# A change to a kernel

A Trainium2 kernel in raw Bass. Each change is traced through the code before it is run; then its result is given, and at the end why.

## The inputs

From the reference program:

~~~python
D_MODEL = 1024
BATCH = 1
SEQ = 512
DEPTH = 1
Q_BLOCK = 128
EPS = 1e-6
MLA_HEADS = 8
MLA_Q_LORA = 384
MLA_KV_LORA = 256
MLA_NOPE = 128
MLA_ROPE = 64
MLA_V = 128
ROPE_BASE = 10000.0
DSA_HEADS = 8
DSA_HEAD_DIM = 128
IDX_HEADS = 8
IDX_DIM = 64
DSA_TOPK_MAX = 256
NSA_HEADS = 8
NSA_GROUPS = 2
NSA_HEAD_DIM = 128
CMP_STRIDE = 16
CMP_LEN = 2 * CMP_STRIDE
CMP_HIDDEN = 256
SEL_BLOCK = 64
SEL_COUNT = 16
WINDOW = 512
REL_BUCKETS = 32
REL_MAX_DIST = 128
REL_HEADS = DSA_HEADS + NSA_HEADS
MEM_LEN = 256
CROSS_HEADS = 4
CROSS_HEAD_DIM = D_MODEL // CROSS_HEADS
D_FF = 4 * D_MODEL
N_BRANCH = 3
BRANCH_WIDTH = D_MODEL
NORM_PRE_MIX, NORM_POST_MIX, NORM_PRE_CROSS, NORM_MEM, NORM_POST_CROSS, NORM_PRE_MLP, NORM_POST_MLP = 0, 1, 2, 3, 4, 5, 6
N_NORMS = 7
D_IN = sum(IN_WIDTHS)
kernel_name = 'hybrid_mla_dsa_nsa_gated_block'
_drawn_inputs = setup_inputs
def setup_inputs(seed: int = 0) -> dict:
    key = jax.random.key(seed)
    ks = jax.random.split(key, 20)
    f32 = jnp.float32
    def nrm(k, shape):
        return jax.random.normal(k, shape, f32)
    def w(k, shape, fan_in):
        return nrm(k, shape) * fan_in ** -0.5
    dk = NSA_HEAD_DIM
    return {
        'x': nrm(ks[0], (BATCH, SEQ, D_MODEL)),
        'mem': nrm(ks[1], (BATCH, MEM_LEN, D_MODEL)),
        'positions': jnp.tile(jnp.arange(SEQ, dtype=jnp.int32)[None, :], (BATCH, 1)),
        'rel_bias': 0.5 * nrm(ks[2], (REL_BUCKETS, REL_HEADS)),
        'norm_gains': 1.0 + 0.05 * nrm(ks[3], (DEPTH, N_NORMS, D_MODEL)),
        'w_in': w(ks[4], (DEPTH, D_MODEL, D_IN), D_MODEL),
        'mla_q_norm': 1.0 + 0.05 * nrm(ks[5], (DEPTH, MLA_Q_LORA)),
        'mla_kv_norm': 1.0 + 0.05 * nrm(ks[6], (DEPTH, MLA_KV_LORA)),
        'mla_w_uq': w(ks[7], (DEPTH, MLA_Q_LORA, MLA_HEADS * (MLA_NOPE + MLA_ROPE)), MLA_Q_LORA),
        'mla_w_ukv': w(ks[8], (DEPTH, MLA_KV_LORA, MLA_HEADS * (MLA_NOPE + MLA_V)), MLA_KV_LORA),
        'nsa_cmp_pos': 0.5 * nrm(ks[9], (DEPTH, 2, CMP_LEN, dk)),
        'nsa_cmp_w1': w(ks[10], (DEPTH, 2, CMP_LEN * dk, CMP_HIDDEN), CMP_LEN * dk),
        'nsa_cmp_w2': w(ks[11], (DEPTH, 2, CMP_HIDDEN, dk), CMP_HIDDEN),
        'w_branch': w(ks[12], (DEPTH, N_BRANCH, BRANCH_WIDTH, D_MODEL), BRANCH_WIDTH),
        'w_out': w(ks[13], (DEPTH, D_MODEL, D_MODEL), D_MODEL),
        'cross_wq': w(ks[14], (DEPTH, D_MODEL, D_MODEL), D_MODEL),
        'cross_wkv': w(ks[15], (DEPTH, D_MODEL, 2 * D_MODEL), D_MODEL),
        'cross_wo': w(ks[16], (DEPTH, D_MODEL, D_MODEL), D_MODEL),
        'mlp_w1': w(ks[17], (DEPTH, D_MODEL, D_FF), D_MODEL),
        'mlp_w2': w(ks[18], (DEPTH, D_FF, D_MODEL), D_FF),
    }
def setup_inputs(seed=0):
    import zlib
    import numpy as np
    out = dict(_drawn_inputs(seed))
    spreads = {}
    factors = {'mla_q_norm': 3.792, 'mla_kv_norm': 2.708}
    for name, (base, spread) in spreads.items():
        noise = np.random.default_rng([zlib.crc32(name.encode()), seed]).standard_normal(out[name].shape)
        drawn = base * np.exp(spread * noise) if base else spread * noise
        out[name] = __import__('jax').numpy.asarray(drawn.astype(out[name].dtype))
    for name, factor in factors.items():
        out[name] = (out[name] * factor).astype(out[name].dtype)
    return out
~~~

## The kernel

This version passes the check below. Parts that the changes do not touch are left out, as marked.

~~~python
from contextlib import ExitStack
import numpy as np
import concourse.bass as bass
import concourse.mybir as mybir
F32 = mybir.dt.float32
F32R = mybir.dt.float32r
I32 = mybir.dt.int32
ALU = mybir.AluOpType
ACT = mybir.ActivationFunctionType
AX = mybir.AxisListType.X
P = 128
T = 512
NT = T // P
D = 1024
KD = D // P
# ... lines 16 to 26 left out
SW = 256
GROUPS = D // SW
# ... lines 29 to 54 left out
def layer(nc, a, out):
# ... lines 56 to 58 left out
    def at(name, shape, kb, dt=F32):
        return nc.alloc_sbuf_tensor_at(name, shape, dt, offset=base + int(kb * KB))
    def sem(name):
        return ctx.enter_context(nc.semaphore(name))
    with ctx:
# ... lines 64 to 121 left out
        gainPost = [at("gain_post0", [P, D], 172), at("gain_post1", [P, D], 180), at("gain_post2", [P, D], 72)]
        gainPre = [at("gain_pre0", [P, D], 176), at("gain_pre1", [P, D], 172)]
        squareJunk = at("square_junk", [P, D], 202)
        scaled = at("y_scaled", [P, NT, T], 64)
# ... lines 126 to 132 left out
        probX = at("cross_probs", [P, NT, MEM], 132)
        probXT = at("cross_probsT", [P, 2, T], 136)
        coH = at("cross_out_high", [P, KD, T], 140, F32R)
# ... lines 136 to 143 stand in the diff
        spareRaw = [at(f"down_raw{i}", [P, KD, SW], 176 + 8 * i) for i in range(3)]
        XA = at("residual_rows_again", [P, NT, D], 48)
        ident = at("ident", [P, P], 206)
# ... lines 147 to 161 left out
        eps = small[:, 279:280]
        spare = small[:, 280:281]
# ... lines 164 to 169 left out
        rowRoot = [small[:, 85 + 4 * j:89 + 4 * j] for j in range(3)]
        rowRstd = [small[:, 97 + 4 * j:101 + 4 * j] for j in range(3)]
# ... lines 172 to 176 left out
        SS = ps("score", [P, 2, T])
        S = [SS[:, 0, :], SS[:, 1, :]]
# ... lines 179 to 191 left out
        def wide(tile, k, c):
            return flat(tile)[:, 0:k * c].rearrange("p (k c) -> p k c", c=c)
# ... lines 194 to 196 left out
        def rows(name, *i):
            w = a[name][0]
            for j in i:
                w = w[j]
            return w.rearrange("(k p) c -> p k c", p=P)
        slabs, slab_at = [], {}
        def slab(name, pieces):
            slab_at[name] = len(slabs)
            slabs.append(pieces)
# ... lines 206 to 217 left out
        def merge_slabs(b, after=lambda name, n: None):
# ... lines 219 to 253 left out
        def row_slab(name, w, n, kk, k0=0):
            slab(name, [(w[:, k0 + 4 * kk:k0 + 4 * kk + 4, n * T:(n + 1) * T], lambda t: wide(t, 4, T))])
# ... lines 256 to 260 left out
        for n in range(2):
            for kk in range(2):
                row_slab(("cv", n, kk), rows("cross_wkv")[:, :, D:2 * D], n, kk)
        for n in range(GROUPS):
            slab(("cq", n), square_slab(rows("cross_wq"), n * SW, (n + 1) * SW))
        for kk in range(2):
            for n in range(2):
                row_slab(("co", n, kk), rows("cross_wo"), n, kk)
        FIRST_UP = len(slabs)
        SEGMENTS, FORMS = 4, 7
# ... lines 271 to 282 stand in the diff
            counts[s % 2] += 16 * len(pieces)
            landed.append(counts[s % 2])
        upRaw = [raw[FIRST_UP % 2], raw[1 - FIRST_UP % 2]]
        w2 = rows("mlp_w2")
        def quarter(g, k, n):
            return w2[:, 8 * g + k:8 * g + 8:2, n * T:(n + 1) * T]
        raw_place = {s: raw[s % 2] for s in range(FIRST_UP)}
# ... lines 290 to 309 stand in the diff
            return [(dst[:, k:k + step, :], src[:, k:k + step, :]) for k in range(0, KD, step)]
        def split_pieces(s, dst, src):
            if s == slab_at["lat", 2]:
                return [(dst[:, :, 0:P + 32], src[:, :, 0:P + 32])]
            if s == slab_at["krik",]:
                return [(dst[:, :, 0:P], src[:, :, 0:P])]
# ... lines 316 to 323 left out
        product_at, takers, ready_at, used_at = {}, [], {}, {}
        events = [0]
        def part(s):
            events[0] += 1
            used_at[s] = events[0]
        def product(name, taker, s=None):
            product_at[name] = len(takers)
            takers.append(taker)
            part(s)
            ready_at[name] = events[0]
# ... lines 334 to 363 left out
        def merge_products(b, after=lambda name, n: None):
# ... lines 365 to 402 left out
        for pair in range(2):
            for kk, n in ((0, 0), (0, 1), (1, 0), (1, 1)) if pair == 0 else ((0, 0), (1, 0), (0, 1), (1, 1)):
                if kk == 0:
                    part(slab_at["co", n, 0])
                else:
                    for t in (2 * pair, 2 * pair + 1):
                        product(("co", n, t), "V", slab_at["co", n, 1])
# ... lines 410 to 426 stand in the diff
        def split_low(s):
            return heldL[held[s]] if s in held else wl[s % 2]
        place_free = {s: used_at[s - 2] for s in range(2, SLABS)}
        place_free[slab_at["co", 0, 0]] = ready_at["cv", 1]
        place_free[slab_at["co", 0, 1]] = used_at[slab_at["cq", 2]]
        place_free[slab_at["co", 1, 1]] = ready_at["cq", 3]
        place_free[slab_at["up", 1]] = used_at[slab_at["co", 1, 0]]
        def row_bank(name, n, t):
            g = product_at[(*name, 0, 0)]
            return G[(g + (n if name == ("co",) else t // 2)) % 2][:, t % 2, :]
# ... lines 437 to 444 stand in the diff
        NSA_TILES = 4 * NT + 2
        def tile_order(unit):
            return range(NT - 1, -1, -1) if unit % 2 else range(NT)
# ... lines 448 to 464 left out
        low_ready = sem("slab_low_ready")
        product_ready = sem("product_ready")
        taken = {"A": sem("product_taken_by_act"), "V": sem("product_taken_by_dve")}
# ... lines 468 to 520 left out
        row_squared = [sem(f"row_squares{j}") for j in range(3)]
        row_summed = [sem(f"row_sums{j}") for j in range(3)]
        row_rooted = [sem(f"row_roots{j}") for j in range(3)]
# ... lines 524 to 530 left out
        first_scaled = sem("first_halves_scaled")
        last_scaled = sem("last_halves_scaled")
        row_inverse = sem("row_inverse")
        out_ready = sem("out_rows_ready")
# ... lines 535 to 544 left out
        up_squared = sem("up_squared")
        up_high = sem("up_high_ready")
        up_ready = sem("up_ready")
        up_relu_done = sem("up_relu_done")
        up_summed = sem("up_sums_ready")
        up_loaded = [sem("up_slab_loaded0"), sem("up_slab_loaded1")]
        quarter_loaded = [sem(f"down_quarter_loaded{i}") for i in range(3)]
        quarter_added = [sem(f"down_quarter_added{i}") for i in range(3)]
        form_copied = sem("form_products_copied")
        form_taken = sem("form_products_taken")
        sums_joined = sem("down_sums_joined")
        spilled = sem("residual_rows_spilled")
        x3_loaded = sem("residual_rows_loaded")
        out_written = sem("out_written")
        source_ready = {s: (loaded[s % 2], landed[s]) for s in range(FIRST_UP)}
# ... lines 560 to 573 stand in the diff
        def out_row(w):
            return w[0].rearrange("(t p) d -> p t d", p=P)
        @block.sync
        def _(sp):
            def load_rows(t):
                sp.dma_start(xN[:, t, :], out_row(a["x"])[:, t, :]).then_inc(s_x[t], 16)
            def load(s):
                if s >= 2:
                    sp.wait_ge(low_ready, split_at[s - 2])
                for src, view in slabs[s]:
                    sp.dma_start(view(raw[s % 2]), src).then_inc(loaded[s % 2], 16)
            first, second = half_pieces(0, raw[0], slabs[0][0][0])
            load_rows(0)
            sp.dma_start(*first).then_inc(s_first, 16)
            load_rows(1)
            sp.dma_start(*second).then_inc(loaded[0], 16)
            for t in range(2, NT):
                load_rows(t)
            sp.dma_start(gainRows[0:56, :], a["norm_gains"][0].rearrange("n (k p) -> (n k) p", p=P)).then_inc(s_setup, 16)
            sp.dma_start(gainRows[56:59, :], a["mla_q_norm"][0].rearrange("(k p) -> k p", p=P)).then_inc(s_setup, 16)
            sp.dma_start(gainRows[59:61, :], a["mla_kv_norm"][0].rearrange("(k p) -> k p", p=P)).then_inc(s_setup, 16)
            sp.dma_start(posRows[:, :], a["nsa_cmp_pos"][0].rearrange("n l d -> (n l) d")).then_inc(s_setup, 16)
            sp.dma_start(tab[:, :], a["rel_bias"]).then_inc(s_setup, 16)
            sp.dma_start(onehot[:, :], a["c_onehot"]).then_inc(s_setup, 16)
            load(1)
            sp.dma_start(turn, a["c_turn"]).then_inc(s_pos, 16)
            sp.dma_start(posI[:, :], a["positions"][0].partition_broadcast(P)).then_inc(s_pos, 16)
            sp.dma_start(strip0[:, :], a["c_strip"]).then_inc(s_strip0, 16)
            for s in range(2, slab_at["cw", 0, 0]):
                load(s)
            sp.wait_ge(attended_taken, 16)
            sp.dma_start(cmpW2[:, :, :, :].rearrange("p n k d -> p (n k) d"),
                         a["nsa_cmp_w2"][0].rearrange("n (k p) d -> p (n k) d", p=P)).then_inc(cmp2_loaded, 16)
            sp.dma_start(late[:, :, :], a["c_late"]).then_inc(cmp2_loaded, 16)
            for s in range(slab_at["cw", 0, 0], FIRST_UP):
                load(s)
            def split_done(name):
                sp.wait_ge(low_ready, split_at[slab_at[name]])
            def load_up(u):
# ... lines 613 to 632 stand in the diff
                    load_up(4 * g + 2)
                else:
                    sp.wait_ge(low_ready, split_at[FIRST_UP - 2])
                    load_up(0)
                    sp.wait_ge(low_ready, split_at[FIRST_UP - 1])
                    load_up(1)
                    split_done(("up", 0))
# ... lines 640 to 642 left out
                    sp.wait_ge(hrow_ready[1], NT)
                    sp.dma_start(kept, XN[:, :, :]).then_inc(spilled, 16)
                    sp.wait_ge(spilled, 16)
                    for j in range(3):
                        load_quarter(spareRaw[j], g, *((0, 0), (0, 1), (1, 1))[j], quarter_loaded[j])
                if g:
# ... lines 649 to 660 stand in the diff
                for n in (1, 0):
                    sp.wait_ge(out_ready, 2 * t + 2 - n)
                    sp.dma_start(out_row(out)[:, t, n * T:(n + 1) * T], XA[:, t, n * T:(n + 1) * T]).then_inc(out_written, 16)
            sp.wait_ge(out_written, 16 * 2 * NT)
        @block.tensor
        def _(pe):
            def free(g):
                if g >= 2:
                    pe.wait_ge(taken[takers[g - 2]], taken_count[g - 2])
            def slab_half(s, half):
                pe.wait_ge(low_ready, split_at[s] - pieces_of[s] + 1 + half)
# ... lines 672 to 770 left out
            def index_pair():
                for half in range(2):
                    n = index_next[0]
                    i, h = 1 + n // 8, n % 8
                    rows = slice(64 * half, 64 * half + 64)
# ... lines 776 to 1036 left out
            def free_tile(name, n, t):
                g = product_at[(*name, n - 1, t)] if n else product_at[(*name, 0, 0)] - 2 + t // 2
                pe.wait_ge(taken[takers[g]], taken_count[g])
            def rows_tile(s, name, n, t, act, a0, first, last):
                high, low = wide(split_high(s), 4, T), wide(split_low(s), 4, T)
                c = slice(t * P, (t + 1) * P)
                if t == 0:
                    slab_half(s, 0)
                for k in range(4):
                    if t == 0 and k == 2 and s in halved:
                        slab_half(s, 1)
                    if name == ("co",) and t < 2:
                        pe.wait_ge(catt_taken, a0 + k + 1)
                    mm = blocks3(row_bank(name, n, t), (act[0][:, a0 + k, c], act[1][:, a0 + k, c]), (high[:, k, :], low[:, k, :]),
                                 first and k == 0, last and k == 3)
                return mm
# ... lines 1053 to 1171 left out
            def up_half(n, half, at_chunk=None):
# ... lines 1173 to 1176 left out
                pe.wait_ge(taken["V"], taken_count[product_at["co", n, NT - 1]])
                return t_mode(slab_at["up", n], dst, both, KD, act, at_chunk)
            pe.wait_ge(hlow[1], 2)
            up_half(0, 0)
            turn_hidden_rows(1, 2)
            up_half(1, 0, lambda k: turn_hidden_rows(1, 3) if k == KD - 4 else None)
# ... lines 1183 to 1189 stand in the diff
                if i % 3 == 2:
                    pe.wait_ge(taken["A"], taken_count[product_at["up", 4 * g + 2]])
                m = FORMS * g + (i - 3 if i >= 3 else (-1, -3, -2)[i])
                if i >= 3 and g == 0:
                    pe.wait_ge(form_copied, m + 1)
                elif i < 3 and g == 1:
# ... lines 1196 to 1201 stand in the diff
                c = slice(t * P, (t + 1) * P)
                for q in pairs:
                    if q == 0 and t == 0:
                        form_free(g, i)
                    if t == 0 and q * pieces_of[s] % 4 == 0:
                        slab_half(s, q * pieces_of[s] // 4)
                    if t == 0 and i in (0, 2):
# ... lines 1209 to 1215 stand in the diff
                    free(product_at["up", u])
                    if g and u == 4 * g:
                        if g == 1:
                            pe.wait_ge(form_copied, FORMS - 1)
# ... lines 1220 to 1247 stand in the diff
            def ready(name):
                act.wait_ge(product_ready, ready_at[name])
            def copy(dst, src, scale=1.0):
                return nc.scalar.activation(dst, src, ACT.Copy, scale=scale)
            def high(s):
                if s >= SLABS:
                    return
                act.wait_ge(*source_ready[s])
                if s >= 2:
                    act.wait_ge(product_ready, place_free[s])
                if s in halved:
                    for dst, src in half_pieces(s, split_high(s), raw_place[s]):
                        copy(dst, src).then_inc(high_ready, 1)
                    return
                for dst, src in split_pieces(s, split_high(s), raw_place[s]):
                    ins = copy(dst, src)
                ins.then_inc(high_ready, 1)
            def bank(name):
                return G[product_at[name] % 2]
            def root(tile):
                nc.scalar.activation(tile, tile, ACT.Sqrt).then_inc(root_done, 1)
# ... lines 1269 to 1273 left out
            def x_high(t):
                ready(("x", t))
                copy(hTH[:, :, t * P:(t + 1) * P], XB[t][:, :, :].rearrange("p b (k c) -> p (b k) c", c=P)).then_inc(hidden_high, 1)
# ... lines 1277 to 1350 left out
            def turned_begin(heads, m):
                rows = [t for _, tiles in heads for t in tiles]
# ... lines 1353 to 1403 left out
            def merge(b, tiles, first_tile):
                heads = [(8 * b + 6 + h, tiles) for h in range(2)]
                turned_begin(heads, first_tile)
                for n in range(GROUPS):
# ... lines 1408 to 1410 left out
                    if n or b:
                        last = product_at["bp", b, n - 1] if n else product_at["bp", b - 1, GROUPS - 1]
# ... lines 1413 to 1511 left out
            def row_square(j, n, t, src):
                u = squares[j]
                squares[j] += 1
                if u >= 2:
                    act.wait_ge(row_squared[j], u - 1)
                nc.scalar.activation(squareJunk[:, u % 2 * T:(u % 2 + 1) * T], src, ACT.Square,
                                     accum_out=rowSquares[j][:, 4 * n + t:4 * n + t + 1]).then_inc(row_squared[j], 1)
# ... lines 1519 to 1521 left out
            def row_root(j, t):
                act.wait_ge(row_summed[j], t + 1)
                r = rowRoot[j][:, t:t + 1]
                nc.scalar.activation(r, r, ACT.Sqrt, bias=eps, scale=1.0 / D).then_inc(row_rooted[j], 1)
# ... lines 1526 to 1628 left out
            row_root(1, 3)
            pre_root(1, 3)
            for t in range(2, NT):
                hidden_tile_high(1, t)
# ... lines 1633 to 1639 stand in the diff
                t = h1[:, u % 2, :, :]
                nc.scalar.activation(t, t, ACT.Square).then_inc(up_squared, 1)
            def up_split(u):
                q = u % 4
                act.wait_ge(up_squared, u + 1)
                copy(formH[:, 0:2, q, :], h1[:, u % 2, :, 0:2 * P])
# ... lines 1646 to 1651 stand in the diff
                    if u % 4 == 3:
                        high(slab_at["up", u] + 2)
                    up_relu(u)
# ... lines 1655 to 1683 stand in the diff
            V = nc.vector
            def link(ins):
                steps[0] += 1
                ins.then_inc(dve_step, 1)
                dve.wait_ge(dve_step, steps[0])
            def ready(name):
                dve.wait_ge(product_ready, ready_at[name])
            def bank(name):
                return G[product_at[name] % 2]
            def low(s):
                if s >= SLABS:
                    return
                if s in halved:
                    halves = zip(half_pieces(s, split_low(s), raw_place[s]), half_pieces(s, split_high(s), raw_place[s]))
                    for n, ((dst, src), (hi, _)) in enumerate(halves):
                        dve.wait_ge(high_ready, split_at[s] - pieces_of[s] + 1 + n)
                        V.tensor_tensor(dst, src, hi.bitcast(F32), ALU.subtract).then_inc(low_ready, 1)
                    return
                dve.wait_ge(high_ready, split_at[s])
                pieces = zip(split_pieces(s, split_low(s), raw_place[s]), split_pieces(s, split_high(s), raw_place[s]))
                for (dst, src), (hi, _) in pieces:
                    ins = V.tensor_tensor(dst, src, hi.bitcast(F32), ALU.subtract)
                ins.then_inc(low_ready, 1)
# ... lines 1707 to 1770 left out
                V.tensor_tensor(dst[:, :], dst[:, :], ropeTmp[:, :], ALU.add).then_inc(taken["V"], 1)
# ... lines 1772 to 1784 left out
                V.tensor_copy(ikT[64:128, :], b[64:128, 0, :]).then_inc(taken["V"], 1)
# ... lines 1786 to 1814 left out
            def index_add(first, last):
                for n in range(first, last):
# ... lines 1817 to 1821 left out
                    else:
                        dve.wait_ge(index_added, n)
                        ins = V.scalar_tensor_tensor(iscore_of(i), r, iw[:, i, h:h + 1], iscore_of(i), ALU.mult, ALU.add)
# ... lines 1825 to 1849 left out
            def normalise(u, slot, gate=None):
# ... lines 1851 to 1853 left out
                if gate is not None:
                    link(ins)
                    ins = V.tensor_tensor(r, r, gate, ALU.mult)
# ... lines 1857 to 1864 left out
            def split_key(h):
                link(V.tensor_copy(krH[h][:, :], krT[h][:, :]))
                ins = V.tensor_tensor(krL[h][:, :], krT[h][:, :], krH[h][:, :].bitcast(F32), ALU.subtract)
# ... lines 1868 to 1870 left out
            def split_query():
# ... lines 1872 to 1874 left out
                for h in range(2):
                    for x in range(2):
                        hi, lo = 64 * x + 32 * h, 64 * x + 32 - 32 * h
                        ins = V.tensor_tensor(qrS[h][lo:lo + 32, :], qrT[hi:hi + 32, :], qrS[h][hi:hi + 32, :].bitcast(F32),
# ... lines 1879 to 1903 left out
            def merge(b):
                for n in range(GROUPS):
# ... lines 1906 to 1918 left out
                    if b:
# ... lines 1920 to 1922 left out
                        ins = V.tensor_tensor(gated[:, :, :], bank(("bp", b, n))[:, :, :], sig[:, :, :], ALU.mult)
                    else:
                        ins = V.tensor_tensor(merged[:, 2 * n:2 * n + 2, :], bank(("bp", b, n))[:, :, :], sig[:, :, :], ALU.mult)
# ... lines 1926 to 1938 left out
            def compress_inputs():
# ... lines 1940 to 1943 left out
                for kv, src in enumerate((kcT, vcT)):
# ... lines 1945 to 1948 left out
                    for r in range(2):
                        row = src[:, r, :]
                        window = bass.AP(row.tensor, row.offset, [row.ap[0], (1, 32), (16, NC)])
                        ins = V.tensor_tensor(flat_[:, r, :, :], window, posT[:, kv * 32:(kv + 1) * 32].unsqueeze(2).broadcast_to((P, 32, NC)), ALU.add)
# ... lines 1953 to 1956 left out
                    for r in range(2):
                        ins = V.tensor_tensor(v[:, :, (2 + r) * NC:(3 + r) * NC], flat_[:, r, :, :],
# ... lines 1959 to 1986 left out
                V.tensor_copy(kT[:, :, :], bank(("kk", r))[:, :, :]).then_inc(taken["V"], 1)
# ... lines 1988 to 2056 left out
                V.tensor_tensor(yN[:, t, c], row_bank(name, n, t), gainPost[j][:, c], ALU.mult).then_inc(taken["V"], 1)
            def row_sum(j, t):
                dve.wait_ge(row_squared[j], row_rank((("wo",), ("co",), ("down",))[j], 1, t) + 1)
                q = rowSquares[j]
                V.tensor_tensor(rowRoot[j][:, t:t + 1], q[:, t:t + 1], q[:, 4 + t:5 + t], ALU.add).then_inc(row_summed[j], 1)
# ... lines 2062 to 2164 left out
            def up_sums(u):
                dve.wait_ge(up_squared, u + 1)
                if u:
                    dve.wait_ge(up_high, 2 * u)
                    dve.wait_ge(up_ready, 2 * u)
# ... lines 2170 to 2173 left out
                link(V.tensor_tensor(formS[:, 1, :], a11, formS[:, 0, :], ALU.subtract))
                V.tensor_tensor(formS[:, 3, :], formS[:, 1, :], a12, ALU.subtract).then_inc(up_summed, 1)
            def up_low(u):
                q = u % 4
                dve.wait_ge(up_high, 2 * u + 1)
                V.tensor_tensor(formL[:, 0:2, q, :], h1[:, u % 2, :, 0:2 * P], formH[:, 0:2, q, :].bitcast(F32), ALU.subtract)
                V.tensor_tensor(formL[:, 2, q, :], h1[:, u % 2, 1, 2 * P:], formH[:, 2, q, :].bitcast(F32), ALU.subtract).then_inc(up_ready, 1)
# ... lines 2181 to 2190 stand in the diff
                if g > 1:
                    dve.wait_ge(form_taken, FORMS * (g - 2) + i + 1)
# ... lines 2193 to 2244 stand in the diff
            Q.memset(krT[0][:, :], 0.0).then_inc(rope_zeroed, 1)
            pool.wait_ge(x_scaled, NT)
            Q.memset(krT[1][:, :], 0.0).then_inc(rope_zeroed, 1)
            pool.wait_ge(setup_taken, 1)
            pool.dma_start(scratch, biasRow[:, :]).then_inc(scratch_written, 16)
            def load_strips(k):
                src = bass.AP(scratch.tensor, 2 * k * (T + P) + 1, [(1, P), (T + P, 2), (1, T)])
                pool.dma_start(strips[:, k % 2, :, :], src).then_inc(strips_loaded[k % 2], 16)
            pool.wait_ge(scratch_written, 16)
            pool.wait_ge(product_ready, ready_at["m4", 3])
# ... lines 2255 to 2257 left out
            for p in range(4):
# ... lines 2259 to 2263 left out
                for h in range(2):
                    for i in range(1, NT):
                        cols = (i + 1) * P
                        ins = Q.tensor_tensor(biased[:, h, TRI[i]:TRI[i] + cols], strip_of(p, h, cols),
                                              selb[:, TRI[i] - P:TRI[i] - P + cols], ALU.add)
                    ins.then_inc(biased_ready, 1)
            def merge(b):
                for n in range(GROUPS):
                    if b == 2 and n == GROUPS - 1:
                        pool.wait_ge(product_ready, ready_at["bg", 2, n])
                        pool.dma_start(memN[:, :, :], out_row(a["mem"])).then_inc(mem_loaded, 16)
                    pool.wait_ge(taken["V"], taken_count[product_at["bp", b, n]])
                    m = merged[:, 2 * n:2 * n + 2, :]
                    Q.tensor_tensor(m, m, gated[:, :, :], ALU.add).then_inc(merge_added, 1)
            merge(1)
            pool.wait_ge(product_ready, ready_at["hid", 1])
# ... lines 2280 to 2287 left out
            def load_gain(dst, norm, signal):
                pool.dma_start(dst[:, :], a["norm_gains"][0, norm].partition_broadcast(P)).then_inc(signal, 16)
            load_gain(gainPost[0], 1, gains_loaded)
            load_gain(gainPre[0], 2, gains_loaded)
            load_gain(gainPost[1], 4, gains_loaded)
            merge(2)
            pool.wait_ge(hlow[0], NT)
# ... lines 2295 to 2301 stand in the diff
                add_quarter(upRaw[1], g, 0, 1, quarter_added[2])
                pool.wait_ge(low_ready, split_at[slab_at["form", g, 0]])
# ... lines 2304 to 2310 stand in the diff
INS = ("x", "mem", "positions", "rel_bias", "norm_gains", "w_in", "mla_q_norm", "mla_kv_norm", "mla_w_uq",
       "mla_w_ukv", "nsa_cmp_pos", "nsa_cmp_w1", "nsa_cmp_w2", "w_branch", "w_out", "cross_wq", "cross_wkv",
       "cross_wo", "mlp_w1", "mlp_w2")
# ... lines 2314 to 2325 left out
~~~

## The check

Each version is built for the chip and then run in the instruction-level simulator with its race detector on. The run must end, and the outputs must be finite and agree with the reference within bounds. A version can fail by a data race, a semaphore race, a deadlock, NaN or inf, wrong values, a read of memory that it has not written, or a refusal by the build. The simulator fills memory that was never written with NaN and refuses most reads of bytes that still belong to an earlier tile.

## Change 1, to the kernel above

~~~diff
--- before.py
+++ after.py
@@ -136,8 +136,6 @@
         coL = at("cross_out_low", [P, KD, T], 156, F32R)
         formH = at("up_forms_high", [P, 7, 4, 2 * P], 96, F32R)
         formL = at("up_forms_low", [P, 7, 4, 2 * P], 124, F32R)
-        h1H = at("up_high", [P, KD, T], 96, F32R)
-        h1L = at("up_low", [P, KD, T], 124, F32R)
         h1 = at("up", [P, 2, 2, T], 152)
         formS = at("up_sums", [P, 4, 2 * P], 160)
         sums = [at(f"down_sum{i}", [P, 2, T], kb) for i, kb in enumerate((80, 84, 88, 92, 164, 168, 172))]
@@ -271,12 +269,8 @@
         for g in range(SEGMENTS):
             for u in range(4 * g, 4 * g + 4):
                 slab(("up", u), square_slab(rows("mlp_w1"), u * SW, (u + 1) * SW))
-            if g < SEGMENTS - 1:
-                for i in range(FORMS):
-                    slab(("form", g, i), [])
-        for n in range(2):
-            for kk in range(2):
-                row_slab(("down", n, kk), rows("mlp_w2"), n, kk, 8 * (SEGMENTS - 1))
+            for i in range(FORMS):
+                slab(("form", g, i), [])
         SLABS = len(slabs)
         landed, counts = [], [0, 0]
         for s, pieces in enumerate(slabs[:FIRST_UP]):
@@ -290,20 +284,17 @@
         for g in range(SEGMENTS):
             for u in range(4 * g, 4 * g + 4):
                 raw_place[slab_at["up", u]] = upRaw[u % 2]
-        for g in range(SEGMENTS - 1):
-            for i, place in enumerate((spareRaw[0], upRaw[0], spareRaw[0], spareRaw[2], upRaw[1], spareRaw[1], upRaw[1])):
+            for i, place in enumerate((spareRaw[0], upRaw[0], spareRaw[0], upRaw[1], spareRaw[2], spareRaw[1], upRaw[1])):
                 raw_place[slab_at["form", g, i]] = place
-        for i, place in enumerate((*spareRaw, upRaw[0])):
-            raw_place[slab_at["down", i // 2, i % 2]] = place
         halved = {slab_at[name] for name in slab_at if name[0] in ("cw", "ck", "cv")}
         halved |= {slab_at[name, 1, n] for name in ("bg", "bp") for n in range(1, GROUPS)}
         halved |= {slab_at[name] for name in (("lat", 0), ("nq", 0), ("kk", 0), ("vv", 0), ("cq", 0), ("wo", 0, 0),
                                               ("up", 0), ("up", 1), ("up", 4), ("up", 8), ("up", 12))}
-        halved |= {slab_at["form", g, i] for g in range(SEGMENTS - 1) for i in range(FORMS)}
+        halved |= {slab_at["form", g, i] for g in range(SEGMENTS) for i in range(FORMS)}
         pieces_of = {s: 2 if s in halved else 1 for s in range(SLABS)}
         pieces_of.update({slab_at[name]: 4 for name in (("bp", 1, 1), ("bg", 1, 2), ("bp", 1, 2), ("bg", 1, 3),
                                                         ("bp", 1, 3), ("nq", 0), ("kk", 0), ("vv", 0))})
-        pieces_of.update({slab_at["form", g, 2]: 4 for g in range(SEGMENTS - 1)})
+        pieces_of.update({slab_at["form", g, 2]: 4 for g in range(SEGMENTS)})
         split_at = [sum(pieces_of[i] for i in range(s + 1)) for s in range(SLABS)]
         def half_pieces(s, dst, src):
             step = KD // pieces_of[s]
@@ -410,17 +401,11 @@
         for g in range(SEGMENTS):
             for u in range(4 * g, 4 * g + 4):
                 product(("up", u), "A", slab_at["up", u])
-            if g < SEGMENTS - 1:
-                for i in range(FORMS):
-                    part(slab_at["form", g, i])
-                    ready_at["form", g, i] = events[0]
-        part(slab_at["down", 0, 0])
-        for t in range(NT):
-            product(("down", 0, t), "V", slab_at["down", 0, 1])
-        for t in range(NT):
-            if t == NT - 1:
-                part(slab_at["down", 1, 0])
-            product(("down", 1, t), "V", slab_at["down", 1, 1])
+            for i in range(FORMS):
+                if g == SEGMENTS - 1 and i == FORMS - 1:
+                    part(None)
+                part(slab_at["form", g, i])
+                ready_at["form", g, i] = events[0]
         held = {slab_at["co", 0, 0]: 0, slab_at["co", 1, 1]: 1}
         def split_high(s):
             return heldH[held[s]] if s in held else wh[s % 2]
@@ -437,8 +422,10 @@
         def form_pair(g, i):
             return (G[product_at["up", 4 * g + 2] % 2] if i % 3 == 2 else FORM[i % 3])[:, :, :]
         def corner(n, t):
-            return sums[((1, 3), (6, 5))[t // 2][n]][:, t % 2, :]
+            return sums[((1, 4), (6, 5))[t // 2][n]][:, t % 2, :]
         def row_rank(name, n, t):
+            if name == ("down",):
+                return t + (2 if t < 2 else 4)
             return 4 * (t // 2) + 2 * n + t % 2 if name == ("co",) else NT * n + t
         taken_count = [takers[:i + 1].count(t) for i, t in enumerate(takers)]
         UNITS_MLA, UNITS_DSA = 8, 16
@@ -560,14 +547,12 @@
         for g in range(SEGMENTS):
             for u in range(4 * g, 4 * g + 4):
                 source_ready[slab_at["up", u]] = (up_loaded[u % 2], 16 * (3 * g + u % 4 // 2 + 1))
-        for g in range(SEGMENTS - 1):
+        for g in range(SEGMENTS):
             for i, ready_for in enumerate(((quarter_loaded[0], 16 * (g + 1)), (up_loaded[0], 16 * (3 * g + 3)),
-                                           (quarter_added[0], 16 * (g + 1)), (quarter_loaded[2], 16 * (g + 1)),
-                                           (quarter_added[2], 16 * (3 * g + 2)), (quarter_added[1], 16 * (g + 1)),
+                                           (quarter_added[0], 16 * (g + 1)), (quarter_added[2], 16 * (3 * g + 2)),
+                                           (quarter_loaded[2], 16 * (g + 1)), (quarter_added[1], 16 * (g + 1)),
                                            (quarter_added[2], 16 * (3 * g + 3)))):
                 source_ready[slab_at["form", g, i]] = ready_for
-        for i in range(4):
-            source_ready[slab_at["down", i // 2, i % 2]] = (quarter_loaded[i], 16 * SEGMENTS) if i < 3 else (up_loaded[0], 16 * 3 * SEGMENTS)
         kept = nc.dram_tensor("residual_scratch", (P, NT, D), F32, kind="Internal").ap()
         scratch = nc.dram_tensor("bias_scratch", (16, T + P), F32, kind="Internal").ap()
         block = ctx.enter_context(nc.Block())
@@ -613,20 +598,13 @@
                 sp.dma_start(upRaw[u % 2][:, :, :], slabs[slab_at["up", u]][0][0]).then_inc(up_loaded[u % 2], 16)
             def load_quarter(place, g, k, n, signal):
                 sp.dma_start(wide(place, 4, T), quarter(g, k, n)).then_inc(signal, 16)
-            def load_down(i, signal):
-                sp.dma_start(wide(raw_place[slab_at["down", i // 2, i % 2]], 4, T),
-                             slabs[slab_at["down", i // 2, i % 2]][0][0]).then_inc(signal, 16)
             for g in range(SEGMENTS):
-                last = g == SEGMENTS - 1
                 if g:
                     split_done(("form", g - 1, 1))
                     load_up(4 * g)
-                    for i, j in ((2, 0), (3, 2), (5, 1)):
+                    for i, j in ((2, 0), (4, 2), (5, 1)):
                         split_done(("form", g - 1, i))
-                        if last:
-                            load_down(j, quarter_loaded[j])
-                        else:
-                            load_quarter(spareRaw[j], g, *((0, 0), (0, 1), (1, 1))[j], quarter_loaded[j])
+                        load_quarter(spareRaw[j], g, *((0, 0), (0, 1), (1, 1))[j], quarter_loaded[j])
                     split_done(("form", g - 1, 6))
                     load_up(4 * g + 1)
                     split_done(("up", 4 * g))
@@ -649,12 +627,9 @@
                     split_done(("up", 4 * g + 1))
                     load_up(4 * g + 3)
                 split_done(("up", 4 * g + 2))
-                if last:
-                    load_down(3, up_loaded[0])
-                else:
-                    load_quarter(upRaw[0], g, 1, 0, up_loaded[0])
-                    split_done(("up", 4 * g + 3))
-                    load_quarter(upRaw[1], g, 0, 0, up_loaded[1])
+                load_quarter(upRaw[0], g, 1, 0, up_loaded[0])
+                split_done(("up", 4 * g + 3))
+                load_quarter(upRaw[1], g, 0, 0, up_loaded[1])
             sp.wait_ge(product_ready, ready_at["up", 15])
             sp.dma_start(XA[:, :, :], kept).then_inc(x3_loaded, 16)
             for t in range(NT):
@@ -1183,7 +1158,7 @@
             pe.wait_ge(hlow[1], NT)
             for n in range(2):
                 up_half(n, 1).then_inc(product_ready, 1)
-            FORM_ACT = (0, 1, 3, 6, 4, 5, 2)
+            FORM_ACT = (0, 1, 3, 4, 6, 5, 2)
             def form_bank(g, i, t):
                 return (G[product_at["up", 4 * g + 2] % 2] if i % 3 == 2 else FORM[i % 3])[:, t, :]
             def form_free(g, i):
@@ -1196,6 +1171,8 @@
                     pe.wait_ge(form_copied, FORMS)
                 elif m >= FORMS:
                     pe.wait_ge(form_taken, m + 1 - FORMS)
+                if g == SEGMENTS - 1 and i == 3:
+                    pe.wait_ge(form_copied, FORMS + 1)
             def form_pairs(g, i, t, pairs):
                 s = slab_at["form", g, i]
                 high, low = wide(wh[s % 2], 4, T), wide(wl[s % 2], 4, T)
@@ -1209,7 +1186,7 @@
                         pe.wait_ge(up_ready, 2 * (4 * g + q) + i // 2 + 1)
                     mm = blocks3(form_bank(g, i, t), (formH[:, FORM_ACT[i], q, c], formL[:, FORM_ACT[i], q, c]),
                                  (high[:, q, :], low[:, q, :]), q == 0, q == 3)
-                if q == 3 and t == 1:
+                if q == 3 and (t == 1 or g == SEGMENTS - 1 and i == FORMS - 1):
                     mm.then_inc(product_ready, 1)
             for g in range(SEGMENTS):
                 for u in range(4 * g if g else 2, 4 * g + 4):
@@ -1220,28 +1197,12 @@
                         else:
                             pe.wait_ge(form_taken, FORMS * (g - 1) - 1)
                     t_mode(slab_at["up", u], two(product_at["up", u]), both, KD, hT).then_inc(product_ready, 1)
-                if g == SEGMENTS - 1:
-                    continue
                 for i, pairs in ((0, range(3)), (1, range(2)), (0, range(3, 4)), (1, range(2, 4))):
                     for t in range(2):
                         form_pairs(g, i, t, pairs)
                 for i in range(2, FORMS):
                     for t in range(2):
                         form_pairs(g, i, t, range(4))
-            up = (h1H, h1L)
-            def down_tile(n, kk, t):
-                if kk == 0:
-                    free_tile(("down",), n, t)
-                if n == 0 and t == 0:
-                    pe.wait_ge(up_ready, 2 * (4 * SEGMENTS - 4) + 2 * kk + 2)
-                mm = rows_tile(slab_at["down", n, kk], ("down",), n, t, up, 4 * kk, kk == 0, kk == 1)
-                if kk or t == NT - 1:
-                    mm.then_inc(product_ready, 1)
-            for kk in range(2):
-                for t in range(NT):
-                    down_tile(0, kk, t)
-            for t, kk in ((0, 0), (1, 0), (0, 1), (1, 1), (2, 0), (2, 1), (3, 0), (3, 1)):
-                down_tile(1, kk, t)
         @block.scalar
         def _(act):
             roots = [0]
@@ -1633,7 +1594,7 @@
             def up_relu(u):
                 ready(("up", u))
                 if u >= 2:
-                    act.wait_ge(up_ready, 2 * u - 2 if u <= 4 * SEGMENTS - 4 else 8 * SEGMENTS - 8 + u - 4 * SEGMENTS + 3)
+                    act.wait_ge(up_ready, 2 * u - 2)
                 nc.scalar.activation(h1[:, u % 2, :, :], bank(("up", u))[:, :, :], ACT.Relu).then_inc(taken["A"], 1)
             def up_square(u):
                 act.wait_ge(taken["A"], taken_count[product_at["up", u]])
@@ -1646,6 +1607,10 @@
                 copy(formH[:, 2, q, :], h1[:, u % 2, 1, 2 * P:]).then_inc(up_high, 1)
                 act.wait_ge(up_summed, u + 1)
                 copy(formH[:, 3:7, q, :], formS[:, :, :]).then_inc(up_high, 1)
+            SUMMED = FORMS * (SEGMENTS - 2)
+            def corner_square(n, t, count):
+                act.wait_ge(form_taken, SUMMED + count)
+                row_square(2, n, t, corner(n, t))
             for g in range(SEGMENTS):
                 last = g == SEGMENTS - 1
                 for u in range(4 * g, 4 * g + 4):
@@ -1655,29 +1620,28 @@
                     if u % 4 != 3:
                         high(slab_at["up", u] + 2)
                     up_square(u)
-                    if last:
-                        act.wait_ge(up_squared, u + 1)
-                        copy(h1H[:, 2 * (u % 4):2 * (u % 4) + 2, :], h1[:, u % 2, :, :]).then_inc(up_high, 1)
-                    else:
-                        up_split(u)
+                    up_split(u)
                 if last:
-                    continue
+                    nc.scalar.activation(spare, eps, ACT.Sqrt)
                 for i in range(FORMS):
                     high(slab_at["form", g, i] + 2)
-                    if g == 0:
+                    if g == 0 or last and i == 0:
                         ready(("form", g, i))
-                        copy(sums[i][:, :, :], form_pair(g, i)).then_inc(form_copied, 1)
-            nc.scalar.activation(spare, eps, ACT.Sqrt)
-            for n in range(2):
-                if n == 0:
-                    high(slab_at["down", 0, 0] + 2)
-                for t in range(NT):
-                    act.wait_ge(taken["V"], taken_count[product_at["down", n, t]])
-                    row_square(2, n, t, corner(n, t))
-                    if n:
-                        row_root(2, t)
-                if n == 0:
-                    high(slab_at["down", 0, 1] + 2)
+                        if last:
+                            act.wait_ge(sums_joined, 2)
+                        copy(sums[3 if last else i][:, :, :], form_pair(g, i)).then_inc(form_copied, 1)
+                    if last and i == 1:
+                        for t in range(2):
+                            corner_square(0, t, 2)
+            for t in range(2):
+                corner_square(1, t, 5)
+            for t in range(2):
+                row_root(2, t)
+            for t in range(2, NT):
+                corner_square(1, t, 6)
+            for t in range(2, NT):
+                corner_square(0, t, 5 + t)
+                row_root(2, t)
         @block.vector
         def _(dve):
             steps = [0]
@@ -2181,10 +2145,6 @@
                 dve.wait_ge(up_high, 2 * u + 2)
                 dve.wait_ge(up_summed, u + 1)
                 V.tensor_tensor(formL[:, 3:7, q, :], formS[:, :, :], formH[:, 3:7, q, :].bitcast(F32), ALU.subtract).then_inc(up_ready, 1)
-            def last_up_low(u):
-                q = slice(2 * (u % 4), 2 * (u % 4) + 2)
-                dve.wait_ge(up_high, 8 * SEGMENTS - 8 + u - 4 * SEGMENTS + 5)
-                V.tensor_tensor(h1L[:, q, :], h1[:, u % 2, :, :], h1H[:, q, :].bitcast(F32), ALU.subtract).then_inc(up_ready, 1)
             def form_sum(g, i):
                 dve.wait_ge(product_ready, ready_at["form", g, i])
                 dve.wait_ge(form_copied, FORMS)
@@ -2193,52 +2153,105 @@
                 d = sums[i][:, :, :]
                 V.tensor_tensor(d, form_pair(g, i), d, ALU.add).then_inc(form_taken, 1)
             def join(n):
-                dst, one, other, op = ((1, 0, 1, ALU.add), (0, 4, 0, ALU.subtract), (2, 2, 0, ALU.add), (3, 2, 3, ALU.subtract),
+                dst, one, other, op = ((1, 0, 1, ALU.add), (0, 3, 0, ALU.subtract), (2, 2, 0, ALU.add), (4, 2, 4, ALU.subtract),
                                        (6, 6, 5, ALU.subtract), (5, 2, 5, ALU.add), (6, 6, 0, ALU.subtract))[n]
                 if n:
                     dve.wait_ge(sums_joined, n)
                 else:
                     dve.wait_ge(form_taken, FORMS * (SEGMENTS - 2))
                 V.tensor_tensor(sums[dst][:, :, :], sums[one][:, :, :], sums[other][:, :, :], op).then_inc(sums_joined, 1)
-            for g in range(SEGMENTS - 1):
+            for g in range(SEGMENTS):
+                last = g == SEGMENTS - 1
                 for u in range(4 * g, 4 * g + 4):
                     low(slab_at["up", u] + 2)
                     up_sums(u)
                     up_low(u)
+                    if last:
+                        for n in range(*((0, 2), (2, 4), (4, 6), (6, 7))[u % 4]):
+                            join(n)
+                if last:
+                    continue
                 for i in range(FORMS):
                     low(slab_at["form", g, i] + 2)
                     if g:
                         form_sum(g, i)
-            for u in range(4 * SEGMENTS - 4, 4 * SEGMENTS):
-                low(slab_at["up", u] + 2)
-                last_up_low(u)
-                for n in range(*((0, 2), (2, 4), (4, 6), (6, 7))[u % 4]):
-                    join(n)
+            SUMMED = FORMS * (SEGMENTS - 2)
+            def last_form(i):
+                low(slab_at["form", SEGMENTS - 1, i] + 2)
+                dve.wait_ge(product_ready, ready_at["form", SEGMENTS - 1, i])
+            def add_form(i, k, op=ALU.add):
+                d = sums[k][:, :, :]
+                return V.tensor_tensor(d, d, form_pair(SEGMENTS - 1, i), op)
+            def scale_last(t):
+                V.tensor_tensor(scaled[:, t, :], corner(1, t), gainPost[2][:, T:], ALU.mult).then_inc(last_scaled, 1)
+            def row_inverted(t):
+                dve.wait_ge(row_rooted[2], t + 1)
+                V.reciprocal(rowRstd[2][:, t:t + 1], rowRoot[2][:, t:t + 1]).then_inc(row_inverse, 1)
+                dve.wait_ge(row_inverse, t + 1)
+            def last_half(t):
+                dve.wait_ge(last_scaled, t + 1)
+                V.scalar_tensor_tensor(XA[:, t, T:], scaled[:, t, :], rowRstd[2][:, t:t + 1], XA[:, t, T:],
+                                       ALU.mult, ALU.add).then_inc(out_ready, 1)
+            def first_half(t):
+                dve.wait_ge(first_scaled, t + 1)
+                src = corner(0, t) if t < 2 else sums[2][:, t - 2, :]
+                V.scalar_tensor_tensor(XA[:, t, 0:T], src, rowRstd[2][:, t:t + 1], XA[:, t, 0:T],
+                                       ALU.mult, ALU.add).then_inc(out_ready, 1)
+            dve.wait_ge(sums_joined, 7)
+            last_form(0)
+            add_form(0, 1).then_inc(form_taken, 1)
+            last_form(1)
+            dve.wait_ge(form_taken, SUMMED + 1)
+            add_form(1, 1).then_inc(form_taken, 1)
+            last_form(2)
+            link(add_form(2, 4))
+            add_form(2, 5).then_inc(form_taken, 1)
             dve.wait_ge(gains3_loaded, 16)
+            for t in range(2):
+                dve.wait_ge(row_squared[2], t + 1)
+                V.tensor_tensor(corner(0, t), corner(0, t), gainPost[2][:, 0:T], ALU.mult).then_inc(first_scaled, 1)
+            last_form(3)
+            dve.wait_ge(form_copied, FORMS + 1)
+            dve.wait_ge(form_taken, SUMMED + 3)
+            u = sums[3][:, :, :]
+            V.tensor_tensor(u, form_pair(SEGMENTS - 1, 3), u, ALU.subtract).then_inc(form_taken, 1)
+            dve.wait_ge(form_taken, SUMMED + 4)
+            for k, op in ((4, ALU.add), (5, ALU.add), (6, ALU.subtract)):
+                d = sums[k][:, :, :]
+                link(V.tensor_tensor(d, d, u, op))
+            last_form(4)
+            add_form(4, 4, ALU.subtract).then_inc(form_taken, 1)
+            dve.wait_ge(form_taken, SUMMED + 5)
+            for t in range(2):
+                scale_last(t)
+            for t in range(2):
+                row_sum(2, t)
             dve.wait_ge(x3_loaded, 16)
-            dve.wait_ge(sums_joined, 7)
-            for n in range(2):
-                low(slab_at["down", 0, n] + 2)
-                for t in range(NT):
-                    ready(("down", n, t))
-                    V.tensor_tensor(corner(n, t), row_bank(("down",), n, t), corner(n, t), ALU.add).then_inc(taken["V"], 1)
-                    if n:
-                        dve.wait_ge(taken["V"], taken_count[product_at["down", 1, t]])
-                        V.tensor_tensor(scaled[:, t, :], corner(1, t), gainPost[2][:, T:], ALU.mult).then_inc(last_scaled, 1)
-                        row_sum(2, t)
-                        dve.wait_ge(row_rooted[2], t + 1)
-                        V.reciprocal(rowRstd[2][:, t:t + 1], rowRoot[2][:, t:t + 1]).then_inc(row_inverse, 1)
-                        dve.wait_ge(row_inverse, t + 1)
-                        dve.wait_ge(last_scaled, t + 1)
-                        V.scalar_tensor_tensor(XA[:, t, T:], scaled[:, t, :], rowRstd[2][:, t:t + 1], XA[:, t, T:],
-                                               ALU.mult, ALU.add).then_inc(out_ready, 1)
-                        dve.wait_ge(first_scaled, t + 1)
-                        V.scalar_tensor_tensor(XA[:, t, 0:T], corner(0, t), rowRstd[2][:, t:t + 1], XA[:, t, 0:T],
-                                               ALU.mult, ALU.add).then_inc(out_ready, 1)
-                if n == 0:
-                    for t in range(NT):
-                        dve.wait_ge(row_squared[2], t + 1)
-                        V.tensor_tensor(corner(0, t), corner(0, t), gainPost[2][:, 0:T], ALU.mult).then_inc(first_scaled, 1)
+            for t in range(2):
+                row_inverted(t)
+                last_half(t)
+                first_half(t)
+            last_form(5)
+            link(add_form(5, 6, ALU.subtract))
+            add_form(5, 5).then_inc(form_taken, 1)
+            dve.wait_ge(form_taken, SUMMED + 6)
+            for t in range(2, NT):
+                scale_last(t)
+            def last_corner(t):
+                dve.wait_ge(product_ready, ready_at["form", SEGMENTS - 1, FORMS - 1] + t - 3)
+                V.tensor_tensor(corner(0, t), form_pair(SEGMENTS - 1, FORMS - 1)[:, t - 2, :], corner(0, t), ALU.add).then_inc(form_taken, 1)
+                dve.wait_ge(form_taken, SUMMED + 5 + t)
+                V.tensor_tensor(sums[2][:, t - 2, :], corner(0, t), gainPost[2][:, 0:T], ALU.mult).then_inc(first_scaled, 1)
+            last_corner(2)
+            row_sum(2, 2)
+            row_inverted(2)
+            last_half(2)
+            last_corner(3)
+            first_half(2)
+            row_sum(2, 3)
+            row_inverted(3)
+            last_half(3)
+            first_half(3)
         @block.gpsimd
         def _(pool):
             Q = nc.gpsimd
@@ -2295,7 +2308,7 @@
             load_gain(gainPre[1], 5, gains2_loaded)
             def add_quarter(place, g, k, n, signal):
                 pool.dma_start(wide(place, 4, T), quarter(g, k, n), accum_op=ALU.add).then_inc(signal, 16)
-            for g in range(SEGMENTS - 1):
+            for g in range(SEGMENTS):
                 pool.wait_ge(quarter_loaded[1], 16 * (g + 1))
                 add_quarter(spareRaw[1], g, 1, 1, quarter_added[1])
                 pool.wait_ge(up_loaded[1], 16 * (3 * g + 3))
@@ -2304,7 +2317,7 @@
                 add_quarter(spareRaw[0], g, 0, 1, quarter_added[0])
                 pool.wait_ge(quarter_added[2], 16 * (3 * g + 1))
                 add_quarter(upRaw[1], g, 1, 1, quarter_added[2])
-                pool.wait_ge(low_ready, split_at[slab_at["form", g, 4]])
+                pool.wait_ge(low_ready, split_at[slab_at["form", g, 3]])
                 add_quarter(upRaw[1], g, 1, 0, quarter_added[2])
             pool.wait_ge(product_ready, ready_at["up", 15])
             load_gain(gainPost[2], 6, gains3_loaded)
~~~

### Trace

1. Hunks in order.
 - h1H and h1L go.
 - The last segment gets seven "form" slabs instead of "down" slabs. Raw places 3 and 4 swap.
 - `halved` and `pieces_of` cover all segments.
 - The down products go; `part(None)` adds an event before the last form 6.
 - `corner` becomes (1,4),(6,5); `row_rank` gets a "down" case.
 - `source_ready` is swapped and extended.
 - SP loses `load_down`. PE gets a new FORM_ACT, an extra `form_copied` wait, an early increment, and loses `down_tile`.
 - ACT gets `up_split` throughout, a copy into sums[3] and `corner_square`.
 - DVE gets the new `join` and a new tail. Pool runs a fourth segment and waits on form 3.

2. Is the arithmetic right? Weights by raw place:
 - form 0 B00, form 1 B10, form 2 B00+B01;
 - form 3 (upRaw[1] after two adds) B00+B01+B11;
 - form 4 (spareRaw[2]) B11, form 5 B01+B11, form 6 all four.
 
 FORM_ACT pairs form 3 with act 4 (S1 = a11-S0) and form 4 with act 6 (S1-a12). Join 1 is `(0, 3, 0, ALU.subtract)`, so u = f3-f0. Corner 4 = f2+u-f4. Its B00 terms cancel, B01 gives a11, and B11 gives a12, which is the product wanted. Corner 1 = f0+f1, corner 5 = f2+u+f5, corner 6 = f6-f5-u. The tail repeats this: `V.tensor_tensor(u, form_pair(SEGMENTS - 1, 3), u, ALU.subtract)` is f3-f0 because sums[3] holds f0. It is then added to 4 and 5 and subtracted from 6; form 4 is subtracted from 4, form 5 is subtracted from 6 and added to 5, and form 6 is added to 6. The signs agree.

3. Does the ACT copy into sums[3] destroy a live value? Join 1 is the only join reading sums[3], and `act.wait_ge(sums_joined, 2)` follows it. DVE reads sums[3] after `form_copied, FORMS + 1` = 8: seven in g=0 and one here.

4. form_taken. Segments 1 and 2 give 14 = SUMMED. The tail makes 15, 16, 17, 18, 19, 20 for forms 0 to 5, then 21 and 22 for the halves of form 6. ACT waits 16 for sums[1], 19 for sums[4], 20 for sums[5], 21 and 22 for sums[6]. Each is the count at which the corner is final; sums[4] and sums[5] have their earlier updates linked.

5. PSUM reuse by PE at g=3. m is 20, 18, 19, then 21 to 24, so the waits are 14, 12, 13, 15, 16, 17, 18. Form 3 reuses FORM[0], which both ACT (copy) and DVE (add) read. The 15 covers DVE and the added wait of 8 covers ACT. Form 6 reuses FORM[0] after 18, which is form 3's read. Form 5 reuses G after 17, after both adds of form 2.

6. Form 6's split increment. `part(None)` raises the event for t=0 and the next part for t=1, matching two increments by PE. last_corner(2) waits ready_at-1 and last_corner(3) ready_at. DVE reads half 0 while PE writes half 1; each half is 512 fp32, 2 KiB, one bank wide. The line placing FORM is left out.

7. form 0 in the last segment: ACT's `copy(sums[3 if last else i][:, :, :], form_pair(g, i))` and DVE's `add_form(0, 1)` read the same two banks. Does anything order them? In `last_form(0)` DVE waits only for the `high` pieces of form 2 and the product. ACT issues high of form 2 before its copy, so the copy may still run when DVE reads. No semaphore separates the two reads. The Trainium skill's PSUM page says two engines reading one bank and quadrant at once raise a collision on the chip, reads against reads included. As a memory dependency it is read against read, with no value at stake in program-order terms. Whether the simulator's detector reports this is not shown by any printed line. It stays open.

8. Squares. Order on ACT: (0,0),(0,1),(1,0),(1,1),(1,2),(1,3),(0,2),(0,3). row_rank gives 2, 3, 6, 7, so row_sum waits 3, 4, 7, 8, covering both halves of each row. The in-place scaling of corner(0,0..1) waits row_squared 1 and 2, after ACT's reads. Corner (0,2..3) scales into sums[2], whose last join readers are past `sums_joined, 7`. first_scaled, last_scaled and row_inverse rise in t order, as their waits require.

9. Deadlock?
 - ACT at i=1 issues high of form 3, then waits 16. DVE needs low of forms 2 and 3, both highs already issued, and the products of forms 0 and 1, needing nothing later.
 - ACT then issues high of form 4, which DVE's last_form(2) needs.
 - gains3 needs pool past low of form 3, done in last_form(1), and up 15.
 - High of form 6 needs the third add into upRaw[1], after that same low, and PE's form 4, which needs 16.
 - ACT's wait for 19 needs DVE's form 4, after low of form 6, whose high precedes it at i=4.
 - row_root 0 and 1 wait for row_sum, which needs squares 3 and 4, issued earlier. x3_loaded needs SP past up 15.
 
 The chain advances.

10. Raw reuse. SP now waits low of form 2, 4, 5 before refilling spareRaw[0], [2], [1]; form 4 reads spareRaw[2], matching. Pool adds (1,0) to upRaw[1] after low of form 3, its reader. load_up(4g+1) waits form 6. Form 3's source count is 16(3g+2), form 6's 16(3g+3): three adds a segment.

11. up_ready now runs to 32, two per unit, so `2 * u - 2` and 2(4g+q)+i//2+1 hold for g=3. formH is rewritten after up 12's product, which follows segment 2's forms in PE's program order, and matmuls complete in that order. formH ends at 124 KiB, formL at 152, h1 at 160, formS at 164, and sums[4..6] at 176.

12. Output. out_ready order is last 0, first 0, last 1, first 1, last 2, first 2, last 3, first 3, as SP's `2 * t + 2 - n` expects. scaled (64 to 72), gainPost[2] (72 to 76) and XA (48 to 64) are disjoint, and their loads follow up 15.

13. Weighing: values, counts and waits close. The riskiest new access is the pair of reads of FORM[0] by ACT and DVE. As far as overwriting goes, it is closed by `pe.wait_ge(form_copied, FORMS + 1)` beside form_taken 15. The remaining risk is that two reads in one bank are reported as a conflict. A pass is the likelier forecast; if it fails, the expected fault is that bank conflict.

Verdict before the run: it passes the check (chance of passing: 73 in 100).

### Result

The version failed with a data race.

~~~text
PsumBankConflict: PSUM bank conflict (core 0): DVE READ(score) and the earlier Activation READ(score) both use PSUM bank 4, partitions 0-31, and nothing orders them: the earlier instruction is Activation instruction #813 and engine DVE is only synchronized with Activation instructions through #812.
Prior Instruction I-10073 : ACT Activation wait:S[down_sums_joined]>=2 out=[dt.float32@down_sum3_141_set:[[1024, 128], [1, 1024]]] in=[dt.float32@score_set:[[1024, 128], [1, 1024]], 0, 1, 0] func=ActivationFunctionType.Copy  update:S[form_products_copied]++1
Current Instruction I-12349 : DVE TensorTensor wait:S[product_ready]>=158 out=[dt.float32@down_sum1_139_set:[[1024, 128], [1, 1024]]] in=[dt.float32@down_sum1_139_set:[[1024, 128], [1, 1024]], dt.float32@score_set:[[1024, 128], [1, 1024]]] op=AluOpType.add  update:S[form_products_taken]++1
~~~

## Trying a fix

Step 7 found this fault. Activation #813 is the copy of form 0 into sums[3]; the DVE TensorTensor into down_sum1 is `add_form(0, 1)`, and both read score bank 4. DVE must wait for `form_copied` at 8 before this add, not only before form 3.

~~~diff
--- before.py
+++ after.py
@@ -2200,4 +2200,5 @@
             dve.wait_ge(sums_joined, 7)
             last_form(0)
+            dve.wait_ge(form_copied, FORMS + 1)
             add_form(0, 1).then_inc(form_taken, 1)
             last_form(1)
~~~

ACT raises `form_copied` to 8 when its copy completes, so DVE's read of the same bank starts after it. The copy needs the high part of form 2, the product of form 0 and `sums_joined` 2, none of which depends on this add, so no cycle forms. No count changes. ACT reads no other form product in the last segment. A second fault in the new tail, hidden so far, is the remaining risk. Chance of passing: 84 in 100.

The patched version passed the check.

The run confirms that one wait for `form_copied` at 8 before `add_form(0, 1)` is enough for this check; the patched version was not run on a chip. It cures the fault and gives up only the overlap of ACT's copy with DVE's first add of form 0. By the printed lines, DVE's later wait for 8 and PE's before form 3 are now redundant: PE's wait for `form_taken` at 15 follows an add that itself follows the copy.

## Why change 1 failed

Rule: ACT and DVE may not use one PSUM bank and quadrant unordered, even if both only read. The PSUM page states it and the check enforces it.

Before the change, ACT alone read the form products of segment 0, and DVE alone read those of segments 1 and 2, where `form_sum` waited `form_copied, FORMS`. The change gives form 0 of the last segment a reader on each engine.

A chip would be exposed as well: the page measured colliding reads raising `PSUM_COLLISION` and mostly returning wrong data. Here ACT reaches its copy just after the last `high` piece of form 2 and DVE reaches its add one `low` piece later, both behind the same product wait, so overlap is plausible; this kernel was not run on a chip.

The trace in hindsight. Step 7 found the exact pair and showed that no semaphore separates it, then left it open. It weighed the pair "As a memory dependency", where two reads put no value at stake. That leaves out what the PSUM page cited in the same step adds: colliding readers mostly get wrong data. The step was right that no line printed before the run says whether the detector reports such a pair.

Step 13 rightly cited `pe.wait_ge(form_copied, FORMS + 1)` against overwriting only, and named the bank conflict as the remaining risk. Its false steps are the claim that the "waits close" and the forecast of a pass: that wait stops PE from overwriting FORM[0] during the copy, but it does not order ACT's copy and DVE's `add_form(0, 1)`. The printed place of DVE's wait, after `last_form(3)`, showed that forms 0 to 2 were added without it, and the `form_copied` wait in `form_sum` showed what was missing.

The counts in steps 4, 5, 8 and 9 recount correctly against the printed lines, and the patched version passed with all of them unchanged.

To carry over. When a change lets two different engines access one PSUM bank and quadrant, even if both only read, check that semaphores order the two accesses, directly or through a third engine; a wait that only protects the bank from the next matmul does not order two readers.
